# A change to a kernel

A Trainium2 kernel in raw Bass for eight cores. Each change is traced through the code before it is run; then its result is given, and at the end why.

## The inputs

From the reference program:

~~~python
D_MODEL = 1024
BATCH = 1
SEQ = 16384
DEPTH = 1
N_MEM = 256
D_MIX = D_MODEL
D_A = D_MIX // 2
D_B = D_MIX - D_A
CONV_A_W = 3
CONV_B_W = 31
D_IN_ALL = 3 * D_A + 2 * D_B
XA_HEADS = 4
XA_HEAD_DIM = D_MODEL // XA_HEADS
D_FF = int(math.ceil((8 * D_MODEL / 3) / 256) * 256)
RMS_EPS = 1e-6
LN_EPS = 1e-5
kernel_name = "hybrid_parallel_conv_groups_xattn_swiglu"
def setup_inputs(seed: int = 0) -> dict:
    key = jax.random.key(seed)
    ks = jax.random.split(key, 24)
    f32 = jnp.float32
    def w(k, shape, fan_in):
        return jax.random.normal(k, shape, f32) * (fan_in ** -0.5)
    def gain(k, n):
        return jnp.ones((n,), f32) + 0.05 * jax.random.normal(k, (n,), f32)
    return {
        "x": jax.random.normal(ks[0], (BATCH, SEQ, D_MODEL), f32),
        "mem": jax.random.normal(ks[1], (BATCH, N_MEM, D_MODEL), f32),
        "mix_pre_g": gain(ks[2], D_MODEL),
        "w_mix_in": w(ks[3], (D_MODEL, D_IN_ALL), D_MODEL),
        "conv_a_w": w(ks[4], (CONV_A_W, D_A), CONV_A_W),
        "conv_b_w": w(ks[5], (CONV_B_W, D_B), CONV_B_W),
        "conv_b_b": 0.02 * jax.random.normal(ks[6], (D_B,), f32),
        "ln_b_g": gain(ks[7], D_B),
        "ln_b_b": 0.02 * jax.random.normal(ks[8], (D_B,), f32),
        "w_mix_out": w(ks[9], (D_MIX, D_MODEL), D_MIX),
        "mix_post_g": gain(ks[10], D_MODEL),
        "xa_pre_g": gain(ks[11], D_MODEL),
        "mem_norm_g": gain(ks[12], D_MODEL),
        "w_q": w(ks[13], (D_MODEL, XA_HEADS * XA_HEAD_DIM), D_MODEL),
        "w_k": w(ks[14], (D_MODEL, XA_HEADS * XA_HEAD_DIM), D_MODEL),
        "w_v": w(ks[15], (D_MODEL, XA_HEADS * XA_HEAD_DIM), D_MODEL),
        "w_o": w(ks[16], (XA_HEADS * XA_HEAD_DIM, D_MODEL), XA_HEADS * XA_HEAD_DIM),
        "xa_post_g": gain(ks[17], D_MODEL),
        "ffn_pre_g": gain(ks[18], D_MODEL),
        "w_gate": w(ks[19], (D_MODEL, D_FF), D_MODEL),
        "w_up": w(ks[20], (D_MODEL, D_FF), D_MODEL),
        "w_down": w(ks[21], (D_FF, D_MODEL), D_FF),
        "ffn_post_g": gain(ks[22], D_MODEL),
    }
~~~

## The kernel

This version passes the check below. Parts that the changes do not touch are left out, as marked.

~~~python
from contextlib import ExitStack
import numpy as np
import concourse.bass as bass
import concourse.mybir as mybir
from concourse.bass_utils import run_bass_kernel_spmd
F32 = mybir.dt.float32
BF16 = mybir.dt.bfloat16
ALU = mybir.AluOpType
AF = mybir.ActivationFunctionType
AX = mybir.AxisListType
NCORES = 8
D = 1024
SEQ = 16384
TPC = SEQ // NCORES
NB = TPC // 128
FT = 512
NF = TPC // FT
HALO = 32
NMEM = 256
DFF = 2816
NJ = DFF // 128
# ... lines 22 to 43 left out
class Waits:
# ... lines 45 to 47 left out
    def wait_ge(self, sem, v):
        if self.passed.get(sem.name, 0) < v:
            self.e.wait_ge(sem, v)
            self.passed[sem.name] = v
def build_program():
    nc = bass.Bass("TRN2", target_bir_lowering=False)
    dr = lambda name, shape, kind="ExternalInput", dt=F32: nc.dram_tensor(name, shape, dt, kind=kind).ap()
    scr = lambda name, shape, dt: nc.dram_tensor(name, shape, dt).ap()
    x_d = dr("x", [NB, 128, D])
# ... lines 57 to 66 left out
    wout_d = dr("w_out", [128, 8, D])
# ... lines 68 to 71 left out
    wgu_d = dr("w_gu", [128, NJ, 2, 8, 128])
    wd_d = dr("w_dn", [128, NJ, D])
    out_d = dr("out", [NB, 128, D], kind="ExternalOutput")
    x2_d = scr("x2", [NB, 128, D], F32)
# ... lines 76 to 78 left out
    with ExitStack() as stack:
        def buf(name, shape, dt, off):
            nbytes = int(np.prod(shape[1:])) * (4 if dt == F32 else 2)
            assert SB_BASE + off + nbytes <= SB_END, (name, off)
            return nc.alloc_sbuf_tensor_at(name, list(shape), dt, offset=SB_BASE + off)
# ... lines 84 to 99 left out
        wqT = buf("wqT", [128, 8, D], BF16, 126976)
        wing = buf("wing", [128, 8, D], BF16, 143616)
        zc = buf("zc", [128, P, 512], BF16, 16640)
        wo = buf("wo", [128, 8, D], BF16, 143616)
        cvx = buf("cvx", [128, 4, (2 + P) * TW], BF16, 160000)
        ev = buf("ev", [128, 3, 512], F32, 178720)
        cat = buf("cat", [128, TPC], F32, 184864)
        hmT = buf("hmT", [128, 8, NMEM], BF16, 193824)
        ones = buf("ones", [128, 128], F32, 197920)
        zph = buf("zph", [128, NG, HT], BF16, 198432)
        mkb = buf("mkb", [128, GC], BF16, 198688)
        hh = buf("hh", [128, 8, HT, P], BF16, 198720)
        zh = buf("zh", [HALO, 512], BF16, 199232)
        KT = buf("KT", [128, 8, NMEM], BF16, 200704)
# ... lines 114 to 122 stand in the diff
        pb = buf("pb", [128, 2, D], BF16, 151552)
        G3 = buf("G3", [128, D], F32, 155648)
        G1 = buf("G1", [128, D], F32, 161792)
        xr = buf("xr", [128, 4, D], F32, 178176)
        tms = [buf("tm%d" % i, [128, D], F32, o) for i, o in enumerate((194560, 143360))]
        hs = buf("hs", [128, 2, D], BF16, 198656)
        junk = buf("junk", [128, D], BF16, 202752)
        hs2 = buf("hs2", [128, D], BF16, 204800)
        G2 = buf("G2", [128, D], F32, 206848)
        wgu = buf("wgu", [128, NJ, 2, 8, 128], BF16, 0)
        wd = buf("wd", [128, NJ, D], BF16, 90112)
        actb = buf("actb", [128, NJ, FT], BF16, 143360)
        sg = buf("sg", [128, 2, FT], F32, 165888)
        sgb = buf("sgb", [128, D], BF16, 165888)
        h3 = [buf("h3a", [128, 8, FT], BF16, 169984), buf("h3b", [128, 8, FT], BF16, 135168)]
# ... lines 138 to 142 left out
        st = buf("st", [128, NST, 4], F32, o + 256)
        mx = buf("mx", [128, 4, 12], F32, o + 512)
        ident = buf("ident_s", [128, 128], BF16, o + 704)
        slot = [xr[:, i, :] for i in range(4)] + [xs[:, i, :] for i in range(4)]
        hst = [hs[:, 0, :], hs[:, 1, :], hs2[:, :]]
        pp = [stack.enter_context(nc.psum_tensor("pp%d" % i, [128, 1024], F32)) for i in range(4)]
        def tbv(h):
            return pp[0][:, h * 512:(h + 1) * 512].bitcast(BF16)
        def hcols(kc, s0, s1, t0, t1):
            return hT[:, kc, :].rearrange("p (s t) -> p s t", t=TW)[:, s0:s1, t0:t1]
        def sem(name):
            return stack.enter_context(nc.semaphore(name))
        l_xT = [[sem("l_xT%d_%d" % (i, k)) for k in range(5)] for i in range(3)]
        l_wc = [sem("l_wc%d" % c) for c in range(4)]
# ... lines 157 to 166 stand in the diff
            "p_r", "p_cv", "p_glu", "p_h", "p_kv", "p_b", "p_zt", "p_conv", "p_nt"))
        p_A, p_B, p_out, p_ta, p_sc, p_tp, p_t3, p_gu = (sem(n) for n in (
            "p_A", "p_B", "p_out", "p_ta", "p_sc", "p_tp", "p_t3", "p_gu"))
        a_sq, a_lg, a_r, a_cv, a_glu, a_kv, a_cat, a_zt, a_yb, a_am, a_bm = (sem(n) for n in (
            "a_sq", "a_lg", "a_r", "a_cv", "a_glu", "a_kv", "a_cat", "a_zt", "a_yb", "a_am", "a_bm"))
        a_sqp, a_sqa, a_sq3, a_exp, a_ta, a_t3, a_sg = (sem(n) for n in (
            "a_sqp", "a_sqa", "a_sq3", "a_exp", "a_ta", "a_t3", "a_sg"))
        o_ac, o_cv, o_e, o_r, o_le, o_ln = (sem(n) for n in ("o_ac", "o_cv", "o_e", "o_r", "o_le", "o_ln"))
        d_c, d_ac, d_h, d_cv, d_z, d_wc, d_cat, d_ya = (sem(n) for n in (
            "d_c", "d_ac", "d_h", "d_cv", "d_z", "d_wc", "d_cat", "d_ya"))
        d_conv, d_st, d_ag, d_nb, d_ln, d_am, d_bm, a_ln = (sem(n) for n in (
            "d_conv", "d_st", "d_ag", "d_nb", "d_ln", "d_am", "d_bm", "a_ln"))
        d_t, d_x, d_ha, d_max, d_rec, d_p, d_pT, d_h3, d_a = (sem(n) for n in (
            "d_t", "d_x", "d_ha", "d_max", "d_rec", "d_p", "d_pT", "d_h3", "d_a"))
# ... lines 181 to 183 left out
        CVO = [(0, 0), (0, 1), (0, 2), (1, 0), (1, 1), (1, 2), (0, 3), (1, 3)]
        CVO += [(q, c) for q in range(2, NQ) for c in range(4)]
        CI = order(CVO)
        RAFTER = {(0, 2): 1, (0, 3): 2, (2, 1): 3, (3, 1): 4, (4, 1): 5}
        GS = [("g", 0), ("g", 1), ("g", 2), ("hz",), ("g", 3), ("g", 4), ("kv", 0), ("g", 5), ("g", 6), ("b", 0),
              ("g", 7), ("g", 8), ("hzp",), ("g", 9), ("g", 10), ("b", 1), ("g", 11), ("g", 12), ("g", 13), ("b", 2),
              ("g", 14), ("kv", 1), ("g", 15), ("b", 3)]
        GI = order([n for n in GS if n[0] in ("g", "hz")])
        EV = [("c",) + u for u in CVO] + [n for n in GS if n[0] in ("g", "hz")]
        EVI = order(EV)
        def ev_slot(n):
            return EVI[n] % 3
        def ev_used(n):
            return (d_z, GI[n]) if n in GI else (d_cv, CI[n[1:]])
# ... lines 198 to 204 stand in the diff
            if 0 <= s - 3 < NB:
                OUTO.append(NB + s - 3)
            if 0 <= s - 4 < NB:
                RS.append(("p", NB + s - 4))
            if s < NB:
                RS.append(("p", s))
            if 0 <= s - 4 < 4:
                RS.append(("f", s - 4))
            if s < NB:
                RS.append(("a", s))
            if 0 <= s - 4 < NB:
                DXO.append(NB + s - 4)
            if s < NB:
                DXO.append(s)
            if 0 <= s - 2 < NB:
                TO.append(("a", s - 2))
            if 0 <= s - 5 < 4:
                TO.append(("f", s - 5))
            if s in NSTEP:
                TO += [("n", NSTEP[s], 0), ("n", NSTEP[s], 1)]
            if 0 <= s - 3 < NB:
                TO.append(("p", s - 3))
        OUTO += list(range(2 * NB, 3 * NB))
        DXO += list(range(2 * NB, 3 * NB))
        for t in range(NF):
# ... lines 230 to 236 stand in the diff
        for n in GS:
            if n[0] == "kv":
                PO += [("kv", n[1], 0), ("kv", n[1], 1)]
            elif n[0] == "b":
# ... lines 241 to 249 stand in the diff
                PO.append(("gu", 0, 3))
            if 0 <= s - 3 < NB:
                PO.append(("p", NB + s - 3))
        for t in range(NF):
            PO += [("gu", t, j) for j in range(4 if t == 0 else 0, NJ)] + [("p", 2 * NB + 4 * t + b) for b in range(4)]
        PAIR = {n: 1 + i % 3 for i, n in enumerate(PO)}
        assert len(PAIR) == len(PO)
        HSO = []
        for s in range(NB):
            if 0 <= s - 4 < 4:
                HSO.append(("f", s - 4))
            HSO.append(("a", s))
        HS = {n: i % 3 for i, n in enumerate(HSO)}
        HS.update({("f", B): B % 2 for B in range(4, NB)})
        last, HS_BEFORE = {}, {}
# ... lines 265 to 271 stand in the diff
        def placed(n, s):
            nload[s] += 1
            XL[n] = (s, nload[s])
        for b in range(NB):
            placed(("r", b), b % 8)
        for t in range(NF):
            if t + 1 < NF:
                for b in range(4):
                    placed(("f", 4 * t + 4 + b), b)
            for b in range(4):
                placed(("o", 4 * t + b), b)
        for kind, frm in (("x2", "r"), ("out", "o")):
            for b in range(NB):
                s = XL[(frm, b)][0]
                nstore[s] += 1
                XS[(kind, b)] = (s, nstore[s])
        def loaded(n):
            s, k = XL[n]
            return l_x[s], 16 * k
        def stored(n):
            s, k = XS[n]
            return s_x[s], 16 * k
        def xtile(n):
            return slot[XL[n][0]]
        def rst(n):
            i = (RI[n] - 1) % NST
            return st[:, i, 0:1], st[:, i, 2:3]
        def tm_of(n):
# ... lines 300 to 305 stand in the diff
            return [(0, 2), (2, 4), (4, 6), (6, 7), (7, 8)] if t < 3 else [(0, 2), (2, 4), (4, 6), (6, 8)]
        def squares(t, k):
            return 5 * min(t, 3) + 4 * max(t - 3, 0) + k + 1
        def summed(t, k):
            return (d_ac, 5 * t + k) if t < 3 else (o_ac, 4 * (t - 3) + k)
        def takes(t, kc):
            if kc < 4:
                return 1
            if kc < 6:
                return 2
            return kc - 2 if t < 3 else 3
        def acc_of(q):
            return acc[:, q % 2, 0:2 * qn(q)]
        def acslot(j):
            return (j + 18) % NJ
        def pe_program(e):
# ... lines 322 to 325 left out
            def pair(n):
                assert PO[taken[0]] == n, (PO[taken[0]], n)
# ... lines 328 to 333 left out
            def tbank(n, freed):
                assert TO[taken[1]] == n, (TO[taken[1]], n)
# ... lines 336 to 423 left out
            def conv(k):
                p = pair(("conv", k))
# ... lines 426 to 435 left out
                i.then_inc(p_conv, 1)
# ... lines 437 to 443 left out
            def outproj(b):
                p = pair(("p", b))
                q.wait_ge(l_wout, 16)
                for n in range(2):
                    free(p, n)
                    for kc in range(8):
# ... lines 450 to 455 left out
                        i = mm(pp[p][:, n * 512:(n + 1) * 512], y, w_out[:, kc, n * 512:(n + 1) * 512], kc, 8)
                i.then_inc(p_out, 1)
                held[p] = ((d_t, DXI[b]), (d_t, DXI[b]))
            def a_mm(dc):
                p = pair(("A", dc))
                q.wait_ge(l_wq, 16)
                q.wait_ge(a_kv, 2)
                for hd in range(4):
                    if hd % 2 == 0:
                        free(p, hd // 2)
                    for e2 in range(2):
                        ec = 2 * hd + e2
                        i = mm(pp[p][:, hd * 256:(hd + 1) * 256], wqT[:, ec, dc * 128:(dc + 1) * 128], KT[:, ec, :], e2, 2)
                i.then_inc(p_A, 1)
                fr = am_done(dc)
                held[p] = (fr, fr)
            def b_mm(rc):
                p = pair(("B", rc))
                q.wait_ge(l_wo, 16)
                q.wait_ge(a_kv, 4)
                for n in range(2):
                    free(p, n)
                    for e2 in range(2):
                        ec = 2 * (rc // 2) + e2
# ... lines 480 to 486 stand in the diff
                t8(lambda kc: hst[HS[("a", i)]][:, kc * 128:(kc + 1) * 128], ("a", i), (a_ta, i + 1)).then_inc(p_ta, 1)
            def t3(B):
                q.wait_ge(d_h3, B + 1)
                t8(lambda kc: hst[HS[("f", B)]][:, kc * 128:(kc + 1) * 128], ("f", B), (a_t3, B + 1)).then_inc(p_t3, 1)
            def scores(i):
                p = pair(("s", i))
                q.wait_ge(a_ta, i + 1)
                q.wait_ge(a_am, 7)
                q.wait_ge(d_am, 1)
                for n in range(2):
                    free(p, n)
                    for kc in range(8):
                        m = mm(pp[p][:, n * 512:(n + 1) * 512], h2T[:, kc, :], Am[:, kc, n * 512:(n + 1) * 512], kc, 8)
                m.then_inc(p_sc, 1)
                held[p] = ((a_exp, 4 * i + 2), (a_exp, 4 * i + 4))
            def tp(i):
                q.wait_ge(d_p, i + 1)
                t8(lambda kc: pb[:, i % 2, kc * 128:(kc + 1) * 128], ("p", i), (d_pT, i + 1)).then_inc(p_tp, 1)
            def attn(i):
                p = pair(("p", NB + i))
                q.wait_ge(d_pT, i + 1)
                q.wait_ge(a_bm, 4)
                q.wait_ge(d_bm, 4)
                for n in range(2):
                    free(p, n)
                    for kc in range(8):
                        m = mm(pp[p][:, n * 512:(n + 1) * 512], pT[:, kc, :], Bm[:, kc, n * 512:(n + 1) * 512], kc, 8)
                m.then_inc(p_out, 1)
                held[p] = ((d_t, DXI[NB + i]), (d_t, DXI[NB + i]))
# ... lines 516 to 523 stand in the diff
                        m = mm(pp[p][:, n * 512:(n + 1) * 512], wgu[:, j, n, kc, :], h3[t % 2][:, kc, :], kc, 8)
                    m.then_inc(p_gu, 1)
                held[p] = ((a_sg, NJ * t + j + 1), (d_a, NJ * t + j + 1))
            def down(t, b):
                n0 = 2 * NB + 4 * t + b
                p = pair(("p", n0))
                for j in range(NJ):
                    q.wait_ge(d_a, NJ * t + j + 1)
                    q.wait_ge(l_wd[j // 2], 16)
                    for n in range(2):
                        if j == 0:
                            free(p, n)
                        m = mm(pp[p][:, n * 512:(n + 1) * 512], actb[:, acslot(j), b * 128:(b + 1) * 128],
                               wd[:, j, n * 512:(n + 1) * 512], j, NJ)
                m.then_inc(p_out, 1)
# ... lines 539 to 546 left out
                    glu(n[1])
                elif n[0] == "hz":
                    glu(None)
                elif n[0] == "hzp":
                    halo_z()
                elif n[0] == "kv":
                    kv(n[1])
                else:
                    b_unit(n[1])
            z_t(1)
            for k in range(8):
                conv(k)
                if k + 2 < 8:
                    z_t(k + 2)
            for dc in range(8):
# ... lines 562 to 568 stand in the diff
                    outproj(s)
                if 0 <= s - 2 < NB:
                    ta(s - 2)
                if 0 <= s - 5 < 4:
                    t3(s - 5)
                if s < NB and s != 2:
# ... lines 575 to 580 stand in the diff
                if 0 <= s - 3 < NB:
                    tp(s - 3)
                if 0 <= s - 2 < NB:
                    scores(s - 2)
                if s == 18:
                    gu(0, 3)
                if 0 <= s - 3 < NB:
                    attn(s - 3)
# ... lines 589 to 595 stand in the diff
        def act_program(e):
            q = Waits(e)
            squared = [(a_sq, 0)]
            def junk_free(sem, v):
                q.wait_ge(*squared[0])
                squared[0] = (sem, v)
            def square(t, part=None):
                n = qn(t)
                for k, (k0, k1) in enumerate(pieces(t)):
                    if part is not None and k not in part:
                        continue
                    q.wait_ge(l_xT[t % 3][k], 16 * (t // 3 + 1))
                    if t:
                        q.wait_ge(*summed(t - 1, takes(t - 1, k1 - 1 if t < NQ else 7)))
                    e.activation(out=sqs[:, k0 * n:k1 * n].rearrange("p (k n) -> p k n", n=n), in_=xTs[t % 3][:, k0:k1, 0:n],
# ... lines 611 to 647 left out
            def norm(n):
                q.wait_ge(d_nb, n + 1)
                for r in range(4 * n, 4 * n + 4):
                    e.activation(out=zc[:, r, :], in_=zc[:, r, :], func=AF.Identity, scale=lns[:, 128 + r:129 + r],
                                 bias=lns[:, 144 + r:145 + r]).then_inc(a_ln, 1)
            def silu(n, cs=range(4)):
                for c in cs:
                    q.wait_ge(p_nt, 2 * n + c // 2 + 1)
                    e.activation(out=yb[:, 4 * n:4 * n + 4, c, :],
                                 in_=tbv(TBANK[("n", n, c // 2)])[:, (c % 2) * 512:(c % 2 + 1) * 512].rearrange(
                                     "p (r t) -> p r t", t=TAU), func=AF.Silu,
                                 scale=sm[:, SM_LNG + c:SM_LNG + c + 1],
                                 bias=sm[:, SM_LNB + c:SM_LNB + c + 1]).then_inc(a_yb, 1)
            def post_sq(n):
                q.wait_ge(p_out, OUTI[n])
                if n >= 2 * NB:
                    q.wait_ge(d_a, NJ * ((n - 2 * NB) // 4 + 1))
# ... lines 665 to 667 left out
            def sqa(i):
                q.wait_ge(d_x, DXI[i])
                junk_free(a_sqa, i + 1)
                e.activation(out=junk[:, :], in_=xtile(("r", i)), func=AF.Square, scale=1.0 / 32.0,
                             accum_out=rst(("a", i))[0]).then_inc(a_sqa, 1)
            def sq3(B):
                if B < 4:
                    q.wait_ge(d_x, DXI[NB + B])
                    junk_free(a_sq3, B + 1)
                    e.activation(out=junk[:, :], in_=xtile(("r", B)), func=AF.Square, scale=1.0 / 32.0,
                                 accum_out=rst(("f", B))[0]).then_inc(a_sq3, 1)
                    return
                q.wait_ge(*loaded(("f", B)))
                q.wait_ge(*hs_read(HS_BEFORE[("f", B)]))
                e.activation(out=hst[HS[("f", B)]], in_=xtile(("f", B)), func=AF.Square, scale=1.0 / 32.0,
                             accum_out=rst(("f", B))[0]).then_inc(a_sq3, 1)
# ... lines 684 to 689 left out
            def t3c(B):
                q.wait_ge(p_t3, B + 1)
                t, b = B // 4, B % 4
                if t == 1:
                    q.wait_ge(*stored(("x2", 14)))
                    q.wait_ge(*stored(("x2", 15)))
                e.activation(out=h3[t % 2][:, :, b * 128:(b + 1) * 128], in_=tbv(TBANK[("f", B)]).rearrange(
                    "p (k n) -> p k n", n=128), func=AF.Copy).then_inc(a_t3, 1)
# ... lines 698 to 705 left out
            def silu_gu(t, j):
                k = NJ * t + j
                q.wait_ge(p_gu, 2 * k + 1)
# ... lines 709 to 747 left out
                elif n[0] == "b" and n[1] < 3:
                    tap(n[1] + 1)
            for k in range(8):
                q.wait_ge(p_zt, k + 1)
                q.wait_ge(p_b, 8 if k else 7)
                e.activation(out=zp[:, k * 8:(k + 1) * 8, HT:TW], in_=tbv(TBANK[("z", k)]).rearrange("p (g t) -> p g t", t=TAU),
                             func=AF.Copy).then_inc(a_zt, 1)
            q.wait_ge(d_c, C_G2)
            def am(dc):
                q.wait_ge(p_A, dc + 1)
                e.activation(out=Am[:, dc, :], in_=pp[PAIR[("A", dc)]][:, :], func=AF.Copy,
                             scale=sm[:, SM_G2 + dc:SM_G2 + dc + 1]).then_inc(a_am, 1)
            def bm(rc):
                q.wait_ge(p_B, rc + 1)
# ... lines 762 to 792 stand in the diff
                    silu_gu(0, 3)
            for t in range(NF):
                for j in range(NJ):
                    if t or j >= 4:
# ... lines 797 to 803 stand in the diff
        def dve_program(e):
            q = Waits(e)
            def stt(out, in0, sc, in1, op0, op1):
                return e.scalar_tensor_tensor(out=out, in0=in0, scalar=sc, in1=in1, op0=op0, op1=op1)
            def tt(out, in0, in1, op):
                return e.tensor_tensor(out=out, in0=in0, in1=in1, op=op)
            def add_squares(t, k):
                n = qn(t)
                a = acc_of(t)
                q.wait_ge(a_sq, squares(t, (1, 2, 2, 3, 4)[k - 1]))
                if k == 1:
                    if t >= 2:
                        q.wait_ge(p_r, t - 1)
                    tt(a, sqs[:, 0:2 * n], sqs[:, 2 * n:4 * n], ADD).then_inc(d_ac, 1)
# ... lines 818 to 871 left out
            def stats(n):
                q.wait_ge(d_conv, 8)
                for r in range(4 * n, 4 * n + 4):
                    e.bn_stats(out=lns[:, r * 6:r * 6 + 6], in_=zc[:, r, :]).then_inc(d_st, 1)
                for r in range(4 * n, 4 * n + 4):
                    q.wait_ge(d_st, r + 1)
                    e.bn_aggr(out=lns[:, 96 + 2 * r:98 + 2 * r], in_=lns[:, r * 6:r * 6 + 6]).then_inc(d_ag, 1)
            def nbias(n):
                q.wait_ge(o_ln, n + 1)
                mv = lns[:, 96 + 8 * n:104 + 8 * n].rearrange("p (r k) -> p r k", k=2)
                stt(lns[:, 144 + 4 * n:148 + 4 * n], mv[:, :, 0], -1.0, lns[:, 128 + 4 * n:132 + 4 * n], MUL, MUL).then_inc(d_nb, 1)
            def norm(n):
                q.wait_ge(d_nb, n + 1)
                for r in range(4 * n, 4 * n + 4):
                    e.tensor_scalar(out=zc[:, r, :], in0=zc[:, r, :], scalar1=lns[:, 128 + r:129 + r],
                                    scalar2=lns[:, 144 + r:145 + r], op0=MUL, op1=ADD).then_inc(d_ln, 1)
            def post_gain(n, g, lg):
                q.wait_ge(p_out, OUTI[n])
# ... lines 890 to 900 left out
            def ha(i):
# ... lines 902 to 905 left out
                e.tensor_scalar(out=hst[HS[("a", i)]], in0=xtile(("r", i)), scalar1=rst(("a", i))[1], scalar2=None,
                                op0=MUL).then_inc(d_ha, 1)
            def h3x(B):
                q.wait_ge(o_r, RI[("f", B)])
                q.wait_ge(l_g2, 16)
                b = HS_BEFORE[("f", B)]
                if b is not None:
                    q.wait_ge(*hs_read(b))
                stt(hst[HS[("f", B)]], xtile(("r", B) if B < 4 else ("f", B)), rst(("f", B))[1], G2[:, :], MUL, MUL).then_inc(d_h3, 1)
# ... lines 915 to 923 left out
            def act_mul(t, j):
                k = NJ * t + j
                q.wait_ge(a_sg, k + 1)
                q.wait_ge(p_gu, 2 * k + 2)
                if t and j == 0:
                    q.wait_ge(p_out, OUTI[2 * NB + 4 * t - 1])
# ... lines 930 to 972 left out
            for n in GS:
# ... lines 974 to 988 left out
                for k in range(parts.get(n, 0)):
# ... lines 990 to 1002 left out
                    conv_a(3, 2)
            q.wait_ge(l_cb, 16)
            for k in range(8):
                q.wait_ge(p_conv, k + 1)
                tt(zc[:, :, k * 64:(k + 1) * 64].rearrange("p r (g c) -> p g r c", c=GC),
                   pp[PAIR[("conv", k)]][:, :].rearrange("p (g r c) -> p g r c", r=P, c=GC),
                   cb[:, k * 64:(k + 1) * 64].rearrange("p (g c) -> p g c", c=GC).unsqueeze(2).broadcast_to(
                       [128, 8, P, GC]), ADD).then_inc(d_conv, 1)
            def bm(rc):
                q.wait_ge(p_B, rc + 1)
                e.tensor_copy(out=Bm[:, rc, :], in_=pp[PAIR[("B", rc)]][:, :]).then_inc(d_bm, 1)
            stats(0)
            q.wait_ge(p_A, 6)
            e.tensor_scalar(out=Am[:, 5, :], in0=pp[PAIR[("A", 5)]][:, :], scalar1=sm[:, SM_G2 + 5:SM_G2 + 6],
# ... lines 1017 to 1029 stand in the diff
                if 0 <= s - 4 < NB:
                    post_gain(NB + s - 4, G3, l_g3)
# ... lines 1032 to 1037 stand in the diff
                    q.wait_ge(p_tp, s - 2)
                    if s > 3:
                        q.wait_ge(p_out, OUTI[NB + s - 4])
# ... lines 1041 to 1048 stand in the diff
                    q.wait_ge(p_sc, s - 1)
                    e.tensor_reduce(out=mx[:, (s - 2) % 4, 0:4], in_=pp[PAIR[("s", s - 2)]][:, :].rearrange(
# ... lines 1051 to 1058 stand in the diff
                for j in range(NJ):
                    if t or j >= 4:
                        act_mul(t, j)
                    if t + 1 < NF and j in (10, 13, 16, 19):
                        h3x(4 * t + 4 + (j - 10) // 3)
                for b in range(4):
                    n = 2 * NB + 4 * t + b
                    post_gain(n, G4, l_g4)
                    post_add(n, ("o", 4 * t + b))
        def pool_program(e):
            q = Waits(e)
            steps = [0]
            def rstd(n):
                ss, r = rst(n)
                if n[0] == "p":
# ... lines 1074 to 1091 left out
                    q.wait_ge(a_sq, squares(t, k))
                    q.wait_ge(*summed(t, k - 1))
                    e.tensor_tensor(out=a, in0=a, in1=sqs[:, 2 * k * n:2 * (k + 1) * n], op=ADD).then_inc(o_ac, 1)
                q.wait_ge(*summed(t, 3))
                e.tensor_tensor(out=a[:, 0:n], in0=a[:, 0:n], in1=a[:, n:2 * n], op=ADD).then_inc(o_ac, 1)
            def edge(c):
                q.wait_ge(d_cv, CI[(NQ - 1, c)])
                v = cvx[:, c, :].rearrange("p (s t) -> p s t", t=TW)
                e.tensor_copy(out=v[:, 0:2, HT:TW], in_=v[:, P:P + 2, HT - 1:TW - 1]).then_inc(o_cv, 1)
            def ln_rstd(n):
                mv = lns[:, 96 + 8 * n:104 + 8 * n].rearrange("p (r k) -> p r k", k=2)
                r = lns[:, 128 + 4 * n:132 + 4 * n]
                q.wait_ge(d_ag, 4 * n + 4)
                e.tensor_scalar(out=r, in0=mv[:, :, 1], scalar1=LN_EPS, scalar2=None, op0=ADD).then_inc(o_le, 1)
# ... lines 1106 to 1112 stand in the diff
                e.dma_start(out=winc[:, c], in_=winc_d[:, c]).then_inc(l_wc[c], 16)
            q.wait_ge(l_xT[0][2], 16)
            load_c(0)
            load_c(1)
            load_c(2)
            q.wait_ge(l_xT[1][2], 16)
            load_c(3)
            add_squares(3)
            for k in range(4):
                e.dma_start(out=wing[:, 2 * k:2 * k + 2, :], in_=wing_d[:, 2 * k:2 * k + 2, :]).then_inc(l_wg[k], 16)
            add_squares(4)
            e.dma_start(out=wsb[:], in_=wsm_d).then_inc(l_wsm, 16)
            e.dma_start(out=wkv[:], in_=wk_d).then_inc(l_wk, 16)
            e.dma_start(out=winb[:], in_=winb_d).then_inc(l_wb, 16)
            add_squares(NQ)
            for c in range(4):
                edge(c)
            q.wait_ge(p_kv, 8)
            e.dma_start(out=wkv[:], in_=wv_d).then_inc(l_wv, 16)
            q.wait_ge(p_kv, 16)
# ... lines 1133 to 1144 stand in the diff
                if s < NB:
                    rstd(("p", s))
                for j in GUL.get(s, []):
                    if j == 4:
                        q.wait_ge(p_nt, 8)
                    if j >= 11:
                        q.wait_ge(p_out, OUTI[4 * ((j - 11) % 4) + 3])
                    load_gu(j)
                if s == 16:
                    for m in (5, 6, 7, 8):
                        load_wd(m)
                if s == 18:
                    q.wait_ge(p_sc, NB)
                    for m in (1, 2, 3, 4):
                        load_wd(m)
                if 0 <= s - 4 < 4:
# ... lines 1161 to 1168 stand in the diff
            load_wd(0)
            for m in (9, 10):
                q.wait_ge(*stored(("x2", 12 + m - 9)))
                load_wd(m)
            for t in range(NF):
                if t + 1 < NF:
                    for b in range(4):
                        rstd(("f", 4 * t + 4 + b))
                for b in range(4):
                    rstd(("p", 2 * NB + 4 * t + b))
        def sp_program(e):
            q = Waits(e)
            def load(n, src):
                s, k = XL[n]
                e.dma_start(out=slot[s], in_=src).then_inc(l_x[s], 16)
            def store(n, dst):
                s, k = XS[n]
                e.dma_start(out=dst, in_=slot[s]).then_inc(s_x[s], 16)
# ... lines 1187 to 1198 left out
                q.wait_ge(d_h, 8 * (t - 2))
                columns(t)
            q.wait_ge(d_z, GI[("hz",)])
            for t in range(HT):
                e.dma_start(out=zh_d[t:t + 1, :].rearrange("t (s c) -> (t s) c", c=512), in_=zh[t * P:(t + 1) * P, :]).then_inc(s_zh, 16)
            q.wait_ge(s_zh, 16 * HT)
            q.wait_ge(p_r, NQ + 1)
            for t in range(HT):
                e.dma_start(out=zT[t:t + 1, :, :, :], in_=zh_d[t:t + 1, :].rearrange("t (s g c) -> t g s c", g=NG, c=GC)).then_inc(l_zT, 16)
            q.wait_ge(d_h, 8 * NQ + 8)
            e.dma_start(out=cb[:], in_=cb_d).then_inc(l_cb, 16)
            q.wait_ge(d_cat, 8)
            e.dma_start(out=G1[:], in_=gain_d[GN_MIXPOST]).then_inc(l_g1, 16)
            q.wait_ge(d_ya, 8)
# ... lines 1213 to 1221 stand in the diff
                q.wait_ge(d_x, DXI[NB + i])
                store(("x2", i), x2_d[i])
                if i + 8 < NB:
                    q.wait_ge(*stored(("x2", i)))
                    if i < 4:
                        q.wait_ge(d_h3, i + 1)
                    load(("r", i + 8), x_d[i + 8])
            q.wait_ge(a_sqp, DXI[2 * NB - 1])
            q.wait_ge(p_t3, 4)
            e.dma_start(out=G4[:], in_=gain_d[GN_FFPOST]).then_inc(l_g4, 16)
            for t in range(NF):
                if t + 1 < NF:
                    for b in range(4):
                        B = 4 * t + 4 + b
                        q.wait_ge(*stored(("x2", B)))
                        if t == 0:
                            q.wait_ge(*stored(("x2", 8 + b)))
                        else:
                            q.wait_ge(*stored(("out", B - 8)))
                        load(("f", B), x2_d[B])
                for b in range(4):
                    B = 4 * t + b
# ... lines 1244 to 1249 stand in the diff
                    if b >= 2:
                        q.wait_ge(d_x, DXI[2 * NB + B - 2])
                        store(("out", B - 2), out_d[B - 2])
                for b in (2, 3):
                    q.wait_ge(d_x, DXI[2 * NB + 4 * t + b])
                    store(("out", 4 * t + b), out_d[4 * t + b])
            for s in range(4):
                q.wait_ge(s_x[s], 16 * nstore[s])
        with nc.Block() as block:
            block.tensor(pe_program)
            block.scalar(act_program)
            block.vector(dve_program)
            block.gpsimd(pool_program)
            block.sync(sp_program)
    return nc
_PROGRAM = None
def kernel(x, mem, mix_pre_g, w_mix_in, conv_a_w, conv_b_w, conv_b_b, ln_b_g, ln_b_b,
# ... lines 1267 to 1301 left out
    gu = np.stack([kmaj(w_gate).reshape(128, 8, NJ, 128), kmaj(w_up).reshape(128, 8, NJ, 128)], axis=0)
    w_gu = c_(gu.transpose(1, 3, 0, 2, 4))
    shared = {
# ... lines 1305 to 1307 left out
        "w_out": kmaj(w_mix_out), "w_k": kmaj(w_k), "w_v": kmaj(w_v), "w_qT": kmaj(f(w_q).T), "w_o": kmaj(w_o),
# ... lines 1309 to 1326 left out
~~~

## The check

Each version is built for the chip and then run in the instruction-level simulator with its race detector on. The run must end, and the outputs must be finite and agree with the reference within bounds. A version can fail by a data race, a semaphore race, a deadlock, NaN or inf, wrong values, a read of memory that it has not written, or a refusal by the build. The simulator fills memory that was never written with NaN and refuses most reads of bytes that still belong to an earlier tile.

## Change 1, to the kernel above

~~~diff
--- before.py
+++ after.py
@@ -114,9 +114,9 @@
         idf = buf("idf", [128, 128], F32, 200704)
         cb = buf("cb_s", [128, 512], F32, 42112)
         VT = buf("VT", [128, 8, NMEM], BF16, 206848)
-        Bm = buf("Bm", [128, 8, D], BF16, 77824)
+        Bm = buf("Bm", [128, 8, D], BF16, 110592)
         Am = buf("Am", [128, 8, D], BF16, 94208)
-        w_out = buf("w_out_s", [128, 8, D], BF16, 110592)
+        w_out = buf("w_out_s", [128, 8, D], BF16, 77824)
         xs = buf("xs", [128, 4, D], F32, 126976)
         h2T = buf("h2T", [128, 8, 128], BF16, 147456)
         pT = buf("pT", [128, 8, 128], BF16, 149504)
@@ -157,10 +157,11 @@
         l_wg = [sem("l_wg%d" % k) for k in range(4)]
         l_wb = sem("l_wb")
         l_wk, l_wv, l_wq, l_wo, l_wout = sem("l_wk"), sem("l_wv"), sem("l_wq"), sem("l_wo"), sem("l_wout")
-        l_gu = [sem("l_gu%d" % j) for j in range(NJ)]
+        l_gu = [sem("l_gu%d" % j) for j in range(NJ // 2)]
         l_wd = [sem("l_wd%d" % j) for j in range(NJ // 2)]
         l_x = [sem("l_x%d" % s) for s in range(8)]
         s_x = [sem("s_x%d" % s) for s in range(8)]
+        l_h3 = [sem("l_h3_%d" % b) for b in range(4)]
         l_sm, l_id, l_cb, l_wsm, l_zT, s_zh = (sem(n) for n in ("l_sm", "l_id", "l_cb", "l_wsm", "l_zT", "s_zh"))
         l_g1, l_g2, l_g3, l_g4 = sem("l_g1"), sem("l_g2"), sem("l_g3"), sem("l_g4")
         p_r, p_cv, p_glu, p_h, p_kv, p_b, p_zt, p_conv, p_nt = (sem(n) for n in (
@@ -198,7 +199,10 @@
         STEPS = range(20)
         OUTO, RS, TO, DXO = [], [], [("R", q) for q in range(6)], []
         TO += [("z", k) for k in range(8)] + [("n", 0, 0), ("n", 0, 1)]
-        NSTEP = {2: 1, 5: 2, 7: 3}
+        NSTEP = {3: 1, 4: 2, 9: 3}
+        STATS = {0: 1, 2: 2, 6: 3}
+        NBIAS = {1: 1, 3: 2, 7: 3}
+        BMD, BMA = [0, 1, 3, 5], [2, 4, 6, 7]
         for s in STEPS:
             if s < NB:
                 OUTO.append(s)
@@ -230,7 +234,8 @@
             if t + 1 < NF:
                 RS += [("f", 4 * t + 4 + b) for b in range(4)]
             RS += [("p", 2 * NB + 4 * t + b) for b in range(4)]
-        TO += [("f", B) for B in range(4, NB)]
+        TD = 4
+        TO += [("f", B) for B in range(4, TD)]
         OUTI, RI, DXI = order(OUTO), order(RS), order(DXO)
         TBANK = {n: i % 2 for i, n in enumerate(TO)}
         PO = [("c",) + u for u in CVO]
@@ -241,9 +246,11 @@
                 PO += [("b", n[1], 0), ("b", n[1], 1)]
             else:
                 PO.append(n)
-        PO += [("conv", k) for k in range(8)] + [("A", dc) for dc in range(8)] + [("B", rc) for rc in range(8)]
+        PO += [("conv", k) for k in range(8)] + [("A", dc) for dc in range(8)] + [("B", rc) for rc in range(4)]
         for s in range(19):
             PO.append(("p", s) if s < NB else ("gu", 0, s - NB))
+            if s == 0:
+                PO += [("B", rc) for rc in range(4, 8)]
             if 0 <= s - 2 < NB:
                 PO.append(("s", s - 2))
             if s == 18:
@@ -265,7 +272,11 @@
         for n in HSO + [("f", B) for B in range(4, NB)]:
             HS_BEFORE[n] = last.get(HS[n])
             last[HS[n]] = n
+        def turned(B):
+            return l_h3[B % 4], 16 * ((B - TD) // 4 + 1)
         def hs_read(n):
+            if n[0] == "f" and n[1] >= TD:
+                return turned(n[1])
             return (p_ta if n[0] == "a" else p_t3), n[1] + 1
         XL, XS = {}, {}
         nload, nstore = [0] * 8, [0] * 8
@@ -300,6 +311,8 @@
             return tms[n // NB % 2]
         def am_done(dc):
             return (d_am, 1) if dc == 5 else (a_am, dc + 1 if dc < 5 else dc)
+        def gu_loaded(j):
+            return l_gu[j % (NJ // 2)], 16 * (j // (NJ // 2) + 1)
         def qn(q):
             return QW if q < NQ else NMEM
         def pieces(t):
@@ -480,7 +493,7 @@
                         i = mm(pp[p][:, n * 512:(n + 1) * 512], VT[:, ec, (rc % 2) * 128:(rc % 2 + 1) * 128],
                                wo[:, ec, n * 512:(n + 1) * 512], e2, 2)
                 i.then_inc(p_B, 1)
-                fr = (d_bm, rc // 2 + 1) if rc % 2 else (a_bm, rc // 2 + 1)
+                fr = (d_bm, BMD.index(rc) + 1) if rc in BMD else (a_bm, BMA.index(rc) + 1)
                 held[p] = (fr, fr)
             def ta(i):
                 q.wait_ge(d_ha, i + 1)
@@ -516,8 +529,12 @@
             def gu(t, j):
                 p = pair(("gu", t, j))
                 if j == 0:
-                    q.wait_ge(a_t3, 4 * t + 4)
-                q.wait_ge(l_gu[j], 16)
+                    if 4 * t < TD:
+                        q.wait_ge(a_t3, 4 * t + 4)
+                    else:
+                        for b in range(4):
+                            q.wait_ge(*turned(4 * t + b))
+                q.wait_ge(*gu_loaded(j))
                 for n in range(2):
                     free(p, n)
                     for kc in range(8):
@@ -562,7 +579,7 @@
                 a_mm(dc)
             n_t(0, 0)
             n_t(0, 1)
-            for rc in range(8):
+            for rc in range(4):
                 b_mm(rc)
             for s in range(19):
                 if s == 2:
@@ -575,6 +592,9 @@
                     outproj(s)
                 elif s >= NB:
                     gu(0, s - NB)
+                if s == 0:
+                    for rc in range(4, 8):
+                        b_mm(rc)
                 if s in NSTEP:
                     n_t(NSTEP[s], 0)
                     n_t(NSTEP[s], 1)
@@ -589,7 +609,7 @@
             for t in range(NF):
                 for j in range(4 if t == 0 else 0, NJ):
                     gu(t, j)
-                    if t + 1 < NF and j in (12, 15, 18, 21):
+                    if 4 * t + 4 < TD and j in (12, 15, 18, 21):
                         t3(4 * t + 4 + (j - 12) // 3)
                 for b in range(4):
                     down(t, b)
@@ -762,31 +782,32 @@
                 e.activation(out=Bm[:, rc, :], in_=pp[PAIR[("B", rc)]][:, :], func=AF.Copy).then_inc(a_bm, 1)
             for dc in (0, 1, 2, 3, 4, 6, 7):
                 am(dc)
-            bm(0)
-            silu(0, (0, 1))
+            silu(0)
             bm(2)
-            silu(0, (2, 3))
-            bm(4)
-            bm(6)
             for s in STEPS:
                 if 0 <= s - 4 < NB:
                     post_sq(NB + s - 4)
                 if 0 <= s - 2 < NB:
                     tac(s - 2)
+                if s == 2:
+                    sqa(1)
                 if 0 <= s - 5 < 4:
                     t3c(s - 5)
                 if s < NB:
                     post_sq(s)
                 elif s < 19:
                     silu_gu(0, s - NB)
+                if s == 0:
+                    for rc in BMA[1:]:
+                        bm(rc)
                 if s in NSTEP:
                     silu(NSTEP[s])
                 if 0 <= s - 4 < 4:
                     sq3(s - 4)
-                if s < NB:
+                if s < NB and s != 1:
                     sqa(s)
-                if s in (4, 6):
-                    norm(s // 2)
+                if NBIAS.get(s, 0) > 1:
+                    norm(NBIAS[s])
                 if 0 <= s - 2 < NB:
                     softmax_exp(s - 2)
                 if s == 18:
@@ -797,7 +818,7 @@
                         silu_gu(t, j)
                     if t + 1 < NF and j in (10, 13, 16, 19):
                         sq3(4 * t + 4 + (j - 10) // 3)
-                    if t + 1 < NF and j in (12, 15, 18, 21):
+                    if 4 * t + 4 < TD and j in (12, 15, 18, 21):
                         t3c(4 * t + 4 + (j - 12) // 3)
                 for b in range(4):
                     post_sq(2 * NB + 4 * t + b)
@@ -1017,13 +1038,9 @@
                             scalar2=None, op0=MUL).then_inc(d_am, 1)
             nbias(0)
             norm(0)
-            stats(1)
+            bm(0)
             bm(1)
             bm(3)
-            nbias(1)
-            norm(1)
-            bm(5)
-            bm(7)
             for s in STEPS:
                 if 0 <= s - 3 < NB:
                     p_norm(s - 3)
@@ -1032,6 +1049,8 @@
                     post_add(NB + s - 4, ("r", s - 4))
                 if s < NB:
                     post_gain(s, G1, l_g1)
+                    if s == 0:
+                        bm(5)
                 elif s < 19:
                     act_mul(0, s - NB)
                 if 0 <= s - 3 < NB:
@@ -1041,8 +1060,12 @@
                     e.tensor_copy(out=pT[:, :, :], in_=tbv(TBANK[("p", s - 3)]).rearrange("p (k n) -> p k n", n=128)).then_inc(d_pT, 1)
                 if s < NB:
                     post_add(s, ("r", s))
-                if s in (4, 6):
-                    nbias(s // 2)
+                if s in NBIAS:
+                    nbias(NBIAS[s])
+                if s == 1:
+                    norm(1)
+                if s == 0:
+                    stats(1)
                 if 0 <= s - 4 < 4:
                     h3x(s - 4)
                 if 0 <= s - 2 < NB:
@@ -1051,8 +1074,8 @@
                         "p (h n) -> p h n", h=4), axis=AX.X, op=ALU.max, negate=True).then_inc(d_max, 1)
                 if s < NB:
                     ha(s)
-                if s in (3, 5):
-                    stats((s + 1) // 2)
+                if s in STATS and s:
+                    stats(STATS[s])
                 if s == 18:
                     act_mul(0, 3)
             for t in range(NF):
@@ -1106,7 +1129,9 @@
                 q.wait_ge(o_le, n + 1)
                 e.tensor_tensor(out=r, in0=r, in1=epsc[:, 0:1].broadcast_to([128, 4]), op=POW).then_inc(o_ln, 1)
             def load_gu(j):
-                e.dma_start(out=wgu[:, j], in_=wgu_d[:, j]).then_inc(l_gu[j], 16)
+                if j >= NJ // 2:
+                    q.wait_ge(*gu_loaded(j - NJ // 2))
+                e.dma_start(out=wgu[:, j], in_=wgu_d[:, j]).then_inc(gu_loaded(j)[0], 16)
             def load_wd(m):
                 e.dma_start(out=wd[:, 2 * m:2 * m + 2, :], in_=wd_d[:, 2 * m:2 * m + 2, :]).then_inc(l_wd[m], 16)
             def load_c(c):
@@ -1133,12 +1158,11 @@
             e.dma_start(out=wqT[:], in_=wq_d).then_inc(l_wq, 16)
             q.wait_ge(p_glu, 2 * len(GI))
             e.dma_start(out=wo[:], in_=wo_d).then_inc(l_wo, 16)
-            q.wait_ge(p_conv, 8)
+            q.wait_ge(p_conv, 3)
             e.dma_start(out=w_out[:], in_=wout_d).then_inc(l_wout, 16)
             ln_rstd(0)
-            ln_rstd(1)
-            GUL = {1: [0], 2: [1], 3: [2], 4: [3], 8: [4, 5], 9: [6, 7], 10: [8, 9], 11: [10]}
-            GUL.update({12: [11, 15], 13: [12, 16], 14: [13], 15: [17], 16: [14, 18]})
+            GUL = {1: [0], 2: [1], 3: [2], 4: [3], 10: [4, 5], 11: [6, 7], 12: [8, 9]}
+            GUL.update({13: [10, 11], 14: [15, 12], 15: [16, 13], 16: [17, 14, 18]})
             for s in STEPS:
                 if 0 <= s - 4 < NB:
                     rstd(("p", NB + s - 4))
@@ -1161,8 +1185,8 @@
                     rstd(("f", s - 4))
                 if s < NB:
                     rstd(("a", s))
-                if s in (3, 5):
-                    ln_rstd((s + 1) // 2)
+                if s in STATS:
+                    ln_rstd(STATS[s])
             q.wait_ge(p_out, OUTI[2 * NB - 1])
             for j in range(19, NJ):
                 load_gu(j)
@@ -1213,9 +1237,10 @@
             for b in range(4):
                 load(("r", b), x_d[b])
             q.wait_ge(p_A, 8)
-            for b in range(4, 8):
+            load(("r", 4), x_d[4])
+            q.wait_ge(p_B, 8)
+            for b in range(5, 8):
                 load(("r", b), x_d[b])
-            q.wait_ge(p_B, 8)
             e.dma_start(out=G3[:], in_=gain_d[GN_XAPOST]).then_inc(l_g3, 16)
             e.dma_start(out=G2[:], in_=gain_d[GN_FFPRE]).then_inc(l_g2, 16)
             for i in range(NB):
@@ -1244,6 +1269,13 @@
                     q.wait_ge(*stored(("x2", B)))
                     if t + 1 < NF:
                         q.wait_ge(d_h3, B + 5)
+                        if B + 4 >= TD:
+                            q.wait_ge(p_gu, 2 * NJ * t)
+                            if t == 0:
+                                q.wait_ge(*stored(("x2", 14)))
+                                q.wait_ge(*stored(("x2", 15)))
+                            e.dma_start_transpose(out=h3[(t + 1) % 2][:, :, b * 128:(b + 1) * 128],
+                                                  in_=hst[HS[("f", B + 4)]]).then_inc(turned(B + 4)[0], 16)
                     else:
                         q.wait_ge(*stored(("out", B - 4)))
                     load(("o", B), x2_d[B])
~~~

### Trace

1. The hunks in order.
   - Buffers: `Bm` moves 77824→110592 and `w_out` 110592→77824.
   - Semaphores: `l_gu` is cut to 11 and `l_h3` x4 is new.
   - Tables: `NSTEP`, `STATS`, `NBIAS`, `BMD`, `BMA` are set. `TO` loses ("f", 4..15), since `TD = 4`. `PO` puts B4..B7 after ("p",0).
   - Helpers: `turned`, `hs_read` and `gu_loaded` are added or changed.
   - PE: `b_mm` frees through `BMD`/`BMA`, `gu` waits on `turned`, B is split, and late `t3` calls go.
   - ACT: order of `silu(0)`, `bm`, `sqa(1)`, `norm`; late `t3c` calls go.
   - DVE: order of `bm`, `stats`, `nbias`, `norm`.
   - Pool: `load_gu` gains a wait, `w_out` is loaded after `p_conv` 3, `GUL` and `ln_rstd` move.
   - SP: r5..r7 wait for `p_B` 8, and `dma_start_transpose` is new.

2. Address map after the swap, in bytes per partition. `w_out` and `Bm` are each 8*1024*2 = 16384 bytes. `w_out` is 77824–94208, `Am` is 94208–110592, `Bm` is 110592–126976. Slice j of `wgu` is 2*8*128*2 = 4096 bytes at 4096*j, so `w_out` covers j = 19, 20, 21 (77824–90112). `wd` starts at 90112, and load m writes 4096 bytes at 90112+4096*m. So m=0 lies in `w_out`, m=1..4 in `Am`, m=5..8 in `Bm` (110592–126976), and m=9,10 in `xs` (126976–135168). Before the change, m=5..8 lay in `w_out`, and j=19..21 with m=0 lay in `Bm`.

3. Does each load into these ranges wait for the new tenant?
   - j=19..21 and `load_wd(0)` come after `q.wait_ge(p_out, OUTI[2 * NB - 1])`, the last attention matmul, which lies after every `outproj` on PE. `w_out` is dead then.
   - m=1..4 follow `q.wait_ge(p_sc, NB)`, after the last reader of `Am`.
   - m=5..8 stand under `if s == 16:` with no wait of their own. The lines are unchanged, but their target is now `Bm`.

4. Which waits has Pool passed by that point at s=16? `GUL[16]` is [17, 14, 18]. For j=17, (17-11)%4 = 2 gives `OUTI[11]`; for j=14 and j=18 the remainder is 3 and the wait is `OUTI[15]`. `OUTO` appends s and then NB+s-3 in each step, so at s=15 it holds 16 outprojections and attentions 0..11 before attention 12: `OUTI[15]` = 28. The step's `rstd(("p", NB + 12))` can at most imply the matmuls of attn(12). The `if s < NB` `rstd` calls are off at s=16, and `load_gu`'s own new waits concern only weight loads. The old protection, outproj(15) finished, was exactly right for `w_out` and says nothing of `Bm`.

5. Who still reads `Bm`? PE runs attn(s-3): attn(13) at s=16, attn(14) at s=17, attn(15) at s=18. Each executes `mm(..., pT[:, kc, :], Bm[:, kc, n * 512:(n + 1) * 512], kc, 8)` over all eight kc. The waits in `attn` are `d_pT`, `a_bm` 4, `d_bm` 4 and those of `free(p, n)`; none names `l_wd`. The four wd loads each carry two rows of `Bm` (m=5 writes kc 0 and 1, m=8 writes kc 6 and 7). For attn(13) a schedule could place the reads either side; attn(15) needs `d_pT` 16 after softmax and transpose of block 15, two steps later. Nothing orders DMA write and matmul read in either direction. Hence a race, and if the load lands first, attention output for the last blocks is multiplied by `w_down` rows.

6. Could Pool be held back by something later than those reads? The next Pool waits, `p_sc` NB and `OUTI[2 * NB - 1]`, come at s=18 and after the loop, behind the issue of m=5..8. The unseen lines 1161 onward also follow. So the issue is not held back.

7. Shared `l_gu`: j and j+11 use one semaphore. `load_gu(11)` waits `l_gu[0]` ≥ 16 before it is issued, so 16 can only be load 0 and 32 only load 11. The order in `GUL` has every j-11 before j (10 stands before 11; 15 needs 4). This closes at `q.wait_ge(*gu_loaded(j - NJ // 2))`.

8. Pairs for the split B: counted by `PO`, B0 x, B1 y, B2 z, B3 x, p0 y, B4 z, B5 x, B6 y, B7 z. B4 needs `a_bm` 1, from bm(2) before the loop. B5 needs `d_bm` 3, from bm(3). B6 needs the `d_t` of post_gain(0), which DVE issues before bm(5). B7 needs B4's `a_bm` 2. No cycle appears.

9. `sqa(1)` at ACT s=2 sits behind `tac(0)`, which needs `p_ta` 1, then ha(0) and sqa(0) of step 0. DVE's ha(1) waits for Pool's `rstd(("a",1))`, which waits for that sqa(1); ACT's s=1 and s=2 work up to there does not need ha(1). It closes.

10. The new transpose: SBUF source [128,1024] BF16, SBUF destination, issued from SP alone, so there is a single transposing stream; the Trainium skill asks HWDGE, a 2-byte dtype and partitions in multiples of 16, all met. For t=0 it writes `h3b` at 135168–143360, slots 6 and 7 of `xs`, behind `stored(("x2", 14))` and `stored(("x2", 15))`. For t=1 it writes `h3a` behind `p_gu` 44, all of gu(0,*). `gu(1,0)` waits all four `l_h3`. The `hs` slot is reused only after `turned(B-2)`. It closes.

11. `w_out` loaded after `p_conv` 3: whether conv 3..7 read 77824–94208 depends on left-out buffer lines. That stays open and is not counted.

12. Weighing: the certain fault is `load_wd(5..8)` at s=16 into the moved `Bm`, unordered with attn(13)–attn(15). The build has no reason seen to refuse it, and no hang was found. The race detector should report a DMA write against PE reads; wrong values would be the consequence of the same fault. The forecast is a data race.

Verdict before the run: it fails with a data race (chance of passing: 4 in 100).

### Result

The version failed with a data race.

~~~text
RaceCondition: Single-core race (core 0)
READ(Bm_78) without proper synchronization with prior op WRITE(wd_95) that updates l_wd5 to 16, but this READ only waited on l_wd5 >= 0. The prior op is SDMA packets on SWDGE queue 0 (qPoolDynamic) engines 0,1,2,3,4,5,6,7,8,9,10,11,12,13,14,15 (#34 on engine 0).
Prior Instruction I-7749 :  PL DMACopy out=[dt.bfloat16@wd_95_set+10240:[[22528, 128], [1, 2048]]] in=[dt.float32@w_dn_set+10240:[[22528, 128], [1, 2048]]] queue=qPoolDynamic mode=Copy oob_is_err=True cce_op=AluOpType.bypass single_packet=False ant_dge_precooked=False  update:S[l_wd5]+=16
Current Instruction I-2785 :  PE Matmult out=[dt.float32@pp3_set:[[1024, 128], [1, 512]]] in=[dt.bfloat16@Bm_78_set:[[8192, 128], [1, 512]], dt.bfloat16@pT_83_set:[[1024, 128], [1, 128]]] start_tensor_calc=True stop_tensor_calc=False tile_size=(128, 128) tile_position=(0, 0) 
~~~

## Trying a fix

Steps 3 to 5 of the trace found this fault. `wd_95_set+10240` is 2*5*1024 elements, so I-7749 is `load_wd(5)`, and I-2785 is an attention matmul at kc 0 of `Bm`, with no wait on `l_wd5`. The repair must issue loads 5 to 8 after the last attention matmul.

~~~diff
--- before.py
+++ after.py
@@ -1175,7 +1175,4 @@
                         q.wait_ge(p_out, OUTI[4 * ((j - 11) % 4) + 3])
                     load_gu(j)
-                if s == 16:
-                    for m in (5, 6, 7, 8):
-                        load_wd(m)
                 if s == 18:
                     q.wait_ge(p_sc, NB)
@@ -1191,5 +1188,6 @@
             for j in range(19, NJ):
                 load_gu(j)
-            load_wd(0)
+            for m in (0, 5, 6, 7, 8):
+                load_wd(m)
             for m in (9, 10):
                 q.wait_ge(*stored(("x2", 12 + m - 9)))
~~~

Loads 5 to 8 now follow `q.wait_ge(p_out, OUTI[2 * NB - 1])`, which counts the last read of `Bm`. Each load keeps its own semaphore, and `down` waits for it; no attention matmul waits for these loads, so no cycle arises. The failed run had reached the attention matmuls, so the earlier moves mostly held. What remains untried is the late part: the transposes into `h3`, their layout, and the reuse of the `hs` slots. Chance of passing: 82 in 100.

The patched version passed the check.

The pass confirms that loads 5 to 8, now behind `OUTI[2 * NB - 1]`, are ordered after `attn(15)`; the late transposes passed with it, though no run tested any hunk alone, and the patched version was not run on a chip. The patch cures the fault and gives up only the early issue of those four loads. `load_gu(19)` to `load_gu(21)` and `load_wd(0)`, now over `w_out`, could by the printed buffers go out once `OUTI[15]` has passed; lines 84 to 99, with further buffers, are left out.

## Why change 1 failed

Before the change these loads hit `w_out`, and `OUTI[15]` proves that its last reader, outproj(15), is done. The deciding rule is in the message and the code: a DMA write needs an order against its readers. The Trainium skill's page "Trainium Architecture — The Big Picture" calls unsynchronised concurrent access to the same memory a real hazard, so a chip could multiply attention by `w_down` rows, depending on timing (not run).

The trace in hindsight. The forecast before the change was run was right, by the real cause. Steps 2 to 5 decided it, and they hold.

Step 10 is false in "reused only after `turned(B-2)`": that holds from B=6. For B=4 and B=5 the earlier tenants are ("a", 14) and ("a", 15), so `hs_read` gives `p_ta` 15 and 16.

Step 6 is likely false in "The next Pool waits, `p_sc` NB and `OUTI[2 * NB - 1]`": `rstd(("p", NB + 13))` at s=17 comes first. Its waits are left out, and it still follows the issue of m=5 to 8. Step 6 is also false in "unseen lines 1161 onward": lines 1161 to 1168 stand in the diff, and they do follow the issue.

Step 9 leans on left-out lines of `ha` and `rstd`. Step 11's doubt about `p_conv` 3 is settled for the simulator, since the patched version keeps that wait and passed.

To carry over. When two SBUF buffers exchange addresses, recompute which later loads overwrite each one, and check that the waits before each load prove the last read of the buffer that now lies there, not only of the one that lay there before.
